# A change to a kernel

A Trainium2 kernel in raw Bass. Each change is traced through the code before it is run; then its result is given, and at the end why.

## The inputs

From the reference program:

~~~python
D_MODEL = 1024
BATCH = 1
SEQ = 1024
DEPTH = 2
CTX_LEN = 256
GRID_W = 64
N_MIXERS = 2
N_HEADS = 16
N_KV_HEADS = 4
HEAD_DIM = D_MODEL // N_HEADS
GROUP = N_HEADS // N_KV_HEADS
Q_WIDTH = N_HEADS * HEAD_DIM
KV_WIDTH = N_KV_HEADS * HEAD_DIM
WINDOW = 128
Q_BLOCK = 128
ROPE_BASE = 10000.0
AXIS_ROT = HEAD_DIM // 2
F_GROUPS = 4
N_EXPERTS = 64
TOP_K = 8
N_EXPERT_GROUPS = 8
TOPK_GROUPS = 4
EXPERT_FF = D_MODEL // 4
SHARED_FF = D_MODEL // 4
ROUTED_SCALE = 2.5
MOE_BLOCK = 128
N_ATTN_LAYERS = (DEPTH + N_MIXERS - 1) // N_MIXERS
N_FNET_LAYERS = DEPTH // N_MIXERS
DEEPNORM_ALPHA = (2.0 * DEPTH) ** 0.25
DEEPNORM_BETA = (8.0 * DEPTH) ** -0.25
LN_EPS = 1e-5
MOD_EPS = 1e-6
kernel_name = "hybrid_swa_fnet_moe_diffusion_trunk"
_drawn_inputs = setup_inputs
def setup_inputs(seed: int = 0) -> dict:
    key = jax.random.key(seed)
    ks = jax.random.split(key, 20)
    f32 = jnp.float32
    D = D_MODEL
    def nrm(k, shape, s):
        return jax.random.normal(k, shape, f32) * s
    qkv_col_scale = jnp.concatenate([jnp.ones((Q_WIDTH + KV_WIDTH,), f32),
                                     jnp.full((KV_WIDTH,), DEEPNORM_BETA, f32)])
    return {
        "x": nrm(ks[0], (BATCH, SEQ, D), 1.0),
        "c": nrm(ks[1], (BATCH, D), 1.0),
        "ctx": nrm(ks[2], (BATCH, CTX_LEN, D), 1.0),
        "c_ctx": nrm(ks[3], (D,), 1.0),
        "w_ada": nrm(ks[4], (DEPTH, D, 6 * D), D ** -0.5),
        "b_ada": nrm(ks[5], (DEPTH, 6 * D), 0.02),
        "ln_g": 1.0 + nrm(ks[6], (DEPTH, 2, D), 0.02),
        "ln_b": nrm(ks[7], (DEPTH, 2, D), 0.02),
        "attn_w_qkv": nrm(ks[8], (N_ATTN_LAYERS, D, Q_WIDTH + 2 * KV_WIDTH), D ** -0.5) * qkv_col_scale,
        "attn_w_o": nrm(ks[9], (N_ATTN_LAYERS, Q_WIDTH, D), Q_WIDTH ** -0.5 * DEEPNORM_BETA),
        "attn_sinks": nrm(ks[10], (N_ATTN_LAYERS, N_HEADS), 0.5),
        "fnet_w": nrm(ks[11], (N_FNET_LAYERS, D, D), D ** -0.5 * DEEPNORM_BETA),
        "router_w": nrm(ks[12], (DEPTH, D, N_EXPERTS), D ** -0.5),
        "router_bias": nrm(ks[13], (DEPTH, N_EXPERTS), 0.01),
        "exp_w_gate": nrm(ks[14], (DEPTH, N_EXPERTS, D, EXPERT_FF), D ** -0.5),
        "exp_w_up": nrm(ks[15], (DEPTH, N_EXPERTS, D, EXPERT_FF), D ** -0.5),
        "exp_w_down": nrm(ks[16], (DEPTH, N_EXPERTS, EXPERT_FF, D), EXPERT_FF ** -0.5 * DEEPNORM_BETA),
        "sh_w_gate": nrm(ks[17], (DEPTH, D, SHARED_FF), D ** -0.5),
        "sh_w_up": nrm(ks[18], (DEPTH, D, SHARED_FF), D ** -0.5),
        "sh_w_down": nrm(ks[19], (DEPTH, SHARED_FF, D), SHARED_FF ** -0.5 * DEEPNORM_BETA),
    }
def setup_inputs(seed=0):
    import zlib
    import numpy as np
    out = dict(_drawn_inputs(seed))
    spreads = {}
    factors = {'attn_sinks': 8.0}
    for name, (base, spread) in spreads.items():
        noise = np.random.default_rng([zlib.crc32(name.encode()), seed]).standard_normal(out[name].shape)
        drawn = base * np.exp(spread * noise) if base else spread * noise
        out[name] = __import__('jax').numpy.asarray(drawn.astype(out[name].dtype))
    for name, factor in factors.items():
        out[name] = (out[name] * factor).astype(out[name].dtype)
    return out
~~~

## The kernel

This version passes the check below. Parts that the changes do not touch are left out, as marked.

~~~python
from contextlib import ExitStack
import numpy as np
import concourse.bass as bass
from concourse import mybir
F32 = mybir.dt.float32
BF16 = mybir.dt.bfloat16
I32 = mybir.dt.int32
U32 = mybir.dt.uint32
ALU = mybir.AluOpType
ACT = mybir.ActivationFunctionType
AX = mybir.AxisListType.X
ds = bass.ds
P = 128
D = 1024
SEQ = 1024
CTX = 256
KT = D // P
NT = SEQ // P
# ... lines 19 to 23 left out
EXPERTS, TOP_K, GROUPS, TOP_GROUPS = 64, 8, 8, 4
# ... lines 25 to 33 left out
UNIT = 32
# ... lines 35 to 53 left out
    def __init__(self, eng, sem, base=0):
        self.eng, self.sem, self.base, self.n = eng, sem, base, 0
# ... lines 56 to 84 left out
    first, last = {}, {}
# ... lines 86 to 112 left out
    before = np.where(p[:, None] <= p[None, :], 0, gone)
    after = np.where(p[None, :] <= p[:, None], 0, gone)
# ... lines 115 to 135 left out
        turns, _, last = schedule(l)
# ... lines 137 to 156 left out
def trunk(nc, A, out):
# ... lines 158 to 164 left out
    with ExitStack() as whole:
# ... lines 166 to 173 left out
            def sem(name):
                made.append(nc.alloc_semaphore(name + tag))
                return made[-1]
# ... lines 177 to 183 left out
        sb, _, sem = pools(whole)
# ... lines 185 to 197 left out
        def fetch_early(sp, layer):
            if layer == 0:
                sp.dma_start(mod[:, 0:2 * D], acc_dram[:, 0]).then_inc(early_sum_in, 16)
            else:
                for j, name in enumerate(("ln_g", "ln_b")):
                    sp.dma_start(mod[:, j * D:(j + 1) * D], A[name][layer, 1:2].to_broadcast([P, D])).then_inc(early_ln_in, 16)
# ... lines 204 to 218 left out
        def normalise(dve, link, r, z, out, eps, n, mul=None, add=None, view=lambda a: a, tmp=None, before=None):
# ... lines 220 to 246 left out
        def project_qkv(kT, v, modc, mask, sink):
# ... lines 248 to 253 left out
            with ExitStack() as ctx:
# ... lines 255 to 308 left out
                def place(n):
                    i, rest = divmod(n, 2 * KT)
                    return ROUNDS[i] + divmod(rest, 2)
                with nc.Block(no_gpsimd_drain=True) as block:
                    @block.sync
                    def _(sp):
# ... lines 315 to 318 left out
                        def later_slice(n):
                            l, q, k, h = place(n)
# ... lines 321 to 326 left out
                        def keep_acc(n):
                            l, q, k, h = place(n)
# ... lines 329 to 350 left out
                        sp.dma_start(sink[:], A["attn_sinks"][0:1].to_broadcast([P, HEADS])).then_inc(first_in, 16)
# ... lines 352 to 375 left out
                    def _(dve):
# ... lines 377 to 383 left out
                        dve.tensor_copy(rows[:], silu[:].unsqueeze(3).to_broadcast([P, 2, KT, B])).then_inc(rows_done, 1)
# ... lines 385 to 405 left out
                        def rotate(s, t):
# ... lines 407 to 411 left out
                            cs = rope[:, t:t + 1, 0:HD].to_broadcast([P, n, HD])
# ... lines 413 to 417 left out
                            for half in range(2):
                                for b in range(2):
                                    last = dve.tensor_tensor(dst[:, :, half, b, :], src[:, :, half, 1 - b, :],
                                                             sn[:, :, half, b, :].to_broadcast([P, n, HD // 4]), ALU.mult)
                            link(last)
                            dve.tensor_tensor(t1[:, 0:QW], t1[:, 0:QW], t2[:, 0:QW], ALU.add)
                            twice = lambda b: b[:, QW:].rearrange("p (h d) -> p h d", d=HD).unsqueeze(2).to_broadcast([P, KV_HEADS, 2, HD])
                            dve.tensor_tensor(kr[:], twice(t1), twice(t2), ALU.add).then_inc(rope_done, 1)
                        def add_slices(s, half):
                            for n in range(begin[s, half], begin[s, half] + bursts[s, half]):
                                l, q, k, h = place(n)
# ... lines 429 to 447 left out
                        for s in range(N + 2):
# ... lines 449 to 462 left out
                            if 0 <= s - 1 < CT:
# ... lines 464 to 466 left out
                                dve.tensor_copy(kr[:], kk.unsqueeze(2).to_broadcast([P, KV_HEADS, 2, HD])).then_inc(rope_done, 1)
# ... lines 468 to 473 left out
                    def _(act):
# ... lines 475 to 477 left out
                        for n, i in enumerate((1, 0)):
                            act.activation(stage[:, i], acc[i], ACT.Copy).then_inc(staged, 1)
                        for n, to in enumerate((modc[:, 0:D], mod[:, 0:D])):
                            act.wait_ge(spread_mm, n + 1)
                            act.activation(to, flat2(psQ[:, 0:2]), ACT.Copy).then_inc(shift_done, 1)
                        def whole_rows(g):
                            act.wait_ge(sum_mm, g + 1)
                            act.activation(mod[:, (2 + g) * D:(3 + g) * D], psT[:].rearrange("p k c -> p (k c)"), ACT.Copy).then_inc(sum_done, 1)
                        for s in range(N + 2):
                            if 0 <= s - 1 < N:
# ... lines 488 to 490 left out
                                act.activation(v[:, slot], psQ[:, 2, KVW:], ACT.Copy)
                                after(act, rope_done, s - 1, 1)
                                act.activation(qk[:, QW:], psQ[:, 2, 0:KVW], ACT.Copy).then_inc(kv_done, 1)
                            if s < N:
                                act.wait_ge(uT_mm, s + 1)
                                after(act, mm_done, s, 1)
                                act.activation(uT[:], psT[:], ACT.Copy).then_inc(uT_done, 1)
                            if CT <= s - 1 < N:
                                act.activation(qk[:, 0:QW], psQ[:, 0:2].rearrange("p a b -> p (a b)"), ACT.Copy).then_inc(qk_done, 1)
                            if s >= N:
                                whole_rows(2 * (s - N))
                            if CT <= s - 2 < N:
# ... lines 503 to 505 left out
                                act.activation(qT[:], psqT[:], ACT.Copy).then_inc(qT_done, 1)
# ... lines 507 to 581 left out
        def attend(kT, v, w_o, oT, first_q, mask, sink):
# ... lines 583 to 587 left out
            with ExitStack() as ctx:
# ... lines 589 to 624 left out
                with nc.Block(no_gpsimd_drain=True) as block:
                    @block.sync
                    def _(sp):
# ... lines 628 to 636 left out
                        sp.dma_start(u_dram[DUMMY:, :].rearrange("p (h c) -> p h c", h=2),
                                     zero.unsqueeze(1).to_broadcast([P, 2, D // 2])).then_inc(zero_out, 16)
                        for l in range(DEPTH):
                            half = y_dram[l].rearrange("(n p j) (h c) -> j h p n c", p=P, j=2, h=2)
                            for h in range(2):
                                sp.dma_start(half[1, h], zero.unsqueeze(1).to_broadcast([P, YROWS // P, D // 2])).then_inc(zero_out, 16)
# ... lines 643 to 649 left out
                    def _(pool):
                        pool.memset(zero, 0.0).then_inc(zeroed, 1)
                        pool.wait_ge(zeroed, 1)
                        for n in range(2 * NT):
                            pool.wait_ge(den_done, n + 1)
                            at_least(pool, den_mm, n)
                            pool.tensor_copy(spread[:], den[:].rearrange("p (a i) -> p i a", a=2).unsqueeze(3).to_broadcast([P, 4, 2, HD])
# ... lines 657 to 716 left out
                    def _(act):
# ... lines 718 to 726 left out
                        def copy(p):
# ... lines 728 to 731 left out
                            act.activation(two[:, 512:2 * width(p)[1]], pair[p % 2][:, 512:2 * width(p)[1]], ACT.Copy).then_inc(copied_a, 1)
# ... lines 733 to 735 left out
                        def shares(n):
                            act.wait_ge(den_mm, n + 1)
                            at_least(act, o_done, n)
                            act.activation(share[:], psR[:], ACT.Copy).then_inc(share_done, 1)
# ... lines 740 to 828 left out
        def mix(layer, src, w, logits, place, moving, ids, skey, slots, small,
                hot, pad, idx, xg, own_sems, first_mm, yo_out, load_in, load_down, expert):
            with ExitStack() as ctx:
# ... lines 832 to 871 left out
                turns, _, _ = schedule(layer)
                hot_done, idx_own, idx_done = (own_sems[n] for n in ("hot_done", "idx_own", "idx_done"))
                gathered = gather_sems[layer]
                psT = ps("mixT", [P, KT, P])
                psY = ps("mixY", [P, 2, 512])
                psG = ps("mixG", [P, 2, FF])
                psR = ps("mixR", [P, 512])
                psD = ps("mixD", [P, 2, 512])
                psP, psC = psY[:, 0], psY[:, 1, 0:2 * E].rearrange("p (a e) -> p a e", a=2)
                psM = psY[:].rearrange("p a (t c) -> p (a t) c", c=P)
                lnp_in, sh_in, r_in, c_in = sem("lnp1_in"), sem("sh_w_in"), sem("r_in"), sem("c_in")
                own, hown, rown = sem("mix_own"), sem("sh_own"), sem("route_own")
                y_mm, u_done, wd_done = sem("y_mm"), sem("u2_done"), sem("sh_down_gated")
                uT_mm, uT_done, l_mm, l_done = (sem(n) for n in ("u2T_mm", "u2T_done", "l_mm", "l_done"))
                ut_done = sem("u2_blocks_done")
                g_mm, e_done, h_done = (sem(n) for n in ("g_mm", "sh_e_done", "sh_h_done"))
                hT_mm, hT_done, d_mm, yo_done = (sem(n) for n in ("hT_mm", "hT_done", "d_mm", "yo_done"))
                u_out = [sem(f"u_out{i}") for i in range(2)]
                sc_done, mask_done, cnt_mm, pos_mm, iota_done = (sem(n) for n in (
                    "r_exp", "r_mask_done", "r_cnt_mm", "r_pos_mm", "r_iota"))
                rank_done, key_mm, ids_done, cat_done, turn_mm, catT_done, ranked_mm = (sem(n) for n in (
                    "r_rank_done", "r_key_mm", "r_ids_done", "r_cat_done", "r_turn_mm", "r_catT_done", "r_ranked_mm"))
                GONE = -3.0e38
                with nc.Block(no_gpsimd_drain=True) as block:
                    @block.sync
                    def _(sp):
                        for j, name in enumerate(("ln_g", "ln_b")):
                            sp.dma_start(lnp[:, j], A[name][layer, 0:1].to_broadcast([P, D])).then_inc(lnp_in, 16)
                        sp.dma_start(wr[:], A["router_w"][layer].rearrange("(p k) n -> p k n", k=KT)).then_inc(sh_in, 16)
                        sp.dma_start(wgu[:, :, 0], A["sh_w_gate"][layer].rearrange("(p k) n -> p k n", k=KT)).then_inc(sh_in, 16)
                        sp.dma_start(wgu[:, :, 1], A["sh_w_up"][layer].rearrange("(p k) n -> p k n", k=KT)).then_inc(sh_in, 16)
                        sp.dma_start(wd[:], A["sh_w_down"][layer].rearrange("(p k) n -> p k n", k=FK)).then_inc(sh_in, 16)
                        sp.dma_start(bias[:], A["router_bias"][layer:layer + 1].to_broadcast([P, E])).then_inc(r_in, 16)
                        sp.dma_start(tri[:].bitcast(mybir.dt.uint16), A["tri"]).then_inc(r_in, 16)
                        sp.dma_start(slots[:], A["slots"]).then_inc(c_in, 16)
                        sp.dma_start(small[:], A["small"]).then_inc(c_in, 16)
                        for t in range(NT):
                            sp.wait_ge(u_done, t + 1)
                            sp.dma_start(u_dram[t * P:(t + 1) * P, :], u[:, t % 2]).then_inc(u_out[t % 2], 16)
                        for t in range(NT):
                            if t == NT - 1:
                                sp.wait_ge(ids_done, 1)
                                sp.wait_ge(y_mm, NT)
                                ex = expert(sp, ORDER[layer][0])
# ... lines 916 to 920 left out
                    def _(pool):
                        pool.iota(moving[:, :, :, 0], [[P, NT], [0, E]], base=0, channel_multiplier=0,
                                  allow_small_or_imprecise_dtypes=True)
                        pool.iota(moving[:, :, :, 1], [[0, NT], [0, E]], base=0, channel_multiplier=1,
                                  allow_small_or_imprecise_dtypes=True)
                        pool.iota(moving[:, :, :, 2], [[0, NT], [0, E]], base=1, channel_multiplier=0,
# ... lines 927 to 932 left out
                        pool.indirect_dma_start(out=xg[:, 0], out_offset=None, in_=u_dram,
                                                in_offset=bass.IndirectOffsetOnAxis(ap=idx[:, 0:1], axis=0)).then_inc(gathered[0], 16)
                    @block.vector
                    def _(dve):
                        tt, ts = dve.tensor_tensor, dve.tensor_scalar
# ... lines 938 to 952 left out
                        def hidden(t):
# ... lines 954 to 957 left out
                            link(tt(e[:], psG[:, 0], e[:], ALU.mult))
                            after(dve, hT_mm, t, 1)
                            tt(hid[:].rearrange("t (k p) -> t p k", k=FK), e[:].rearrange("t (p k) -> t p k", k=FK),
                               psG[:, 1].rearrange("t (p k) -> t p k", k=FK), ALU.mult).then_inc(h_done, 1)
                        dve.wait_ge(lnp_in, 32)
                        for t in range(NT):
                            norms(t)
                            if t == 1:
                                dve.wait_ge(sh_in, 64)
                                tt(wd[:], wd[:], gate2.unsqueeze(1).to_broadcast([P, FK, D]), ALU.mult).then_inc(wd_done, 1)
# ... lines 968 to 976 left out
                        tt(fold, ident[:, 0:E], ident[:, E:], ALU.add)
                        link(ts(sc, sc, 1.0, None, ALU.add))
                        link(dve.reciprocal(sc, sc))
                        link(tt(sel, sc, bias[:].unsqueeze(1).to_broadcast([P, NT, E]), ALU.add))
# ... lines 981 to 987 left out
                        link(tt(gs, t8[:, :, :, 0], t8[:, :, :, 1], ALU.add))
# ... lines 989 to 996 left out
                        link(tt(gm, gr, gs, ALU.is_equal))
                        link(ts(gm, gm, GONE, None, ALU.mult))
                        link(tt(sel.rearrange("p t (g e) -> p t g e", g=GROUPS), sel.rearrange("p t (g e) -> p t g e", g=GROUPS),
                                gm.unsqueeze(3).to_broadcast([P, NT, GROUPS, per]), ALU.add))
# ... lines 1001 to 1006 left out
                        link(tt(m, rep, sel, ALU.not_equal))
                        link(dve.tensor_copy(mb[:], m))
                        for t in range(NT):
                            ins = tt(cb[:, t + 1], cb[:, t], mb[:, t], ALU.add)
# ... lines 1011 to 1013 left out
                        link(tt(wt, sc, m, ALU.mult))
# ... lines 1015 to 1017 left out
                        link(tt(wt, wt, tot.unsqueeze(2).to_broadcast([P, NT, E]), ALU.mult))
# ... lines 1019 to 1021 left out
                        dve.wait_ge(cnt_mm, 1)
                        link(dve.scalar_tensor_tensor(out=key, in0=psC[:, 0], scalar=float(E), in1=slots[:, 0:E], op0=ALU.mult, op1=ALU.add))
                        link(tt(kd, key, fold, ALU.mult))
                        link(dve.tensor_reduce(keycol, kd, AX, ALU.add))
                        link(ts(gt, key, keycol, None, ALU.is_gt))
                        link(dve.tensor_reduce(rank, gt, AX, ALU.add))
                        link(tt(rank, rank, small[:, 4:5], ALU.add))
                        dve.tensor_copy(keys, keycol.to_broadcast([P, P]))
                        link(ts(perm, slots[:, 0:P], rank, None, ALU.is_equal))
                        dve.sem_inc(rank_done, 1)
                        dve.wait_ge(pos_mm, 1)
                        link(dve.scalar_tensor_tensor(out=pl, in0=psP.rearrange("p (t e) -> p t e", e=E), scalar=1.0, in1=m,
                                                      op0=ALU.add, op1=ALU.mult))
                        link(ts(pl, pl, -1.0, None, ALU.add))
                        dve.sem_inc(cat_done, 1)
                        hidden(NT - DEEP + 3)
                        dve.wait_ge(key_mm, 1)
                        dve.tensor_copy(skey[:], psC[:, 1])
                        link(dve.tensor_copy(ids[:], psC[:, 1]))
# ... lines 1041 to 1058 stand in the diff
                        link(dve.tensor_copy(moving[:, :, :, 5], rest))
                    @block.scalar
                    def _(act):
                        def move_u(t):
                            act.wait_ge(ut_done, t + 1)
                            after(act, g_mm, t, DEEP)
                            parts = ut.rearrange("p (k m r) -> p m k r", k=KT, m=P // UNIT)
                            for m in range(P // UNIT):
                                for a in range(P // UNIT):
                                    last = act.activation(uT[m * UNIT:(m + 1) * UNIT, t % DEEP, :, a * UNIT:(a + 1) * UNIT],
                                                          parts[a * UNIT:(a + 1) * UNIT, m], ACT.Copy)
                            last.then_inc(uT_done, 1)
                        def turn_u():
                            act.wait_ge(uT_mm, 1)
                            after(act, g_mm, LAST, DEEP)
                            act.activation(uT[:, LAST % DEEP], psT[:], ACT.Copy).then_inc(uT_done, 1)
                        def turn_h(t):
                            act.wait_ge(hT_mm, t + 1)
                            act.activation(hT[:, t], psR[:, 256:512], ACT.Copy).then_inc(hT_done, 1)
                        def keep(t):
                            act.wait_ge(l_mm, t + 1)
                            act.activation(logits[:, t], psR[:, 0:E], ACT.Copy).then_inc(l_done, 1)
# ... lines 1081 to 1084 left out
                        def store(t):
                            act.wait_ge(d_mm, t + 1)
                            at_least(act, yo_out[t % 2], t // 2 * 16)
                            act.activation(yo[t % 2], psD[:].rearrange("p a b -> p (a b)"), ACT.Copy).then_inc(yo_done, 1)
# ... lines 1089 to 1100 left out
                        keep(NT - 2)
                        store(1)
                        turn_u()
                        turn_h(a - 1)
                        store(2)
                        keep(NT - 1)
                        act.wait_ge(l_done, NT)
                        act.activation(sc, logits[:], ACT.Exp, scale=-1.0).then_inc(sc_done, 1)
                        gates(a)
                        store(3)
                        turn_h(a)
                        gates(a + 1)
                        store(4)
                        turn_h(a + 1)
                        gates(a + 2)
                        store(5)
                        turn_h(a + 2)
                        gates(a + 3)
                        store(6)
                        act.wait_ge(turn_mm, 1)
                        act.activation(catT.rearrange("p t c -> p (t c)"), psT[:].rearrange("p t c -> p (t c)"), ACT.Copy).then_inc(catT_done, 1)
                        turn_h(a + 3)
                        store(7)
                    @block.tensor
                    def _(pe):
                        def mixed(t):
                            if t >= 1:
                                pe.wait_ge(own, 9 * (t - 1) + 1)
                            for c in range(2):
                                for k in range(KT):
                                    last = pe.matmul(psY[:, c], src[:, k, t * P:(t + 1) * P], w[:, k, c * 512:(c + 1) * 512],
                                                     start=k == 0, stop=k == KT - 1)
                            last.then_inc(y_mm, 1)
                        def turn_u(t):
                            pe.wait_ge(u_done, t + 1)
                            for k in range(KT):
                                last = pe.transpose(psT[:, k], u[:, t % 2, k * P:(k + 1) * P], ident[:])
                            last.then_inc(uT_mm, 1)
                        def turn_h(t):
                            pe.wait_ge(h_done, t + 1)
                            at_least(pe, l_done, t + DEEP - 1 if t < NT - DEEP - 1 else t + DEEP if t < NT - DEEP else NT)
                            for k in range(FK):
                                last = pe.transpose(psR[:, 256 + k * P:256 + (k + 1) * P], hid[:, k * P:(k + 1) * P], ident[:])
                            last.then_inc(hT_mm, 1)
                        def gate_up(t):
                            after(pe, h_done, t, 1)
                            for k in range(KT):
                                last = pe.matmul(psG[:], uT[:, t % DEEP, k], wgu[:, k], start=k == 0, stop=k == KT - 1)
                            last.then_inc(g_mm, 1)
# ... lines 1150 to 1166 left out
                        for t in range(NT):
# ... lines 1168 to 1172 left out
                            if t >= DEEP:
                                gate_up(t - DEEP)
# ... lines 1175 to 1184 left out
                        gate_up(a)
                        down(3)
                        turn_h(a)
                        gate_up(a + 1)
                        down(4)
                        turn_h(a + 1)
                        gate_up(a + 2)
# ... lines 1192 to 1197 left out
                        gate_up(a + 3)
# ... lines 1199 to 1208 left out
                        for t in range(NT):
                            last = pe.matmul(psM[:, t], catT[:, t], perm, start=True, stop=True)
                        last.then_inc(ranked_mm, 1)
                        pe.wait_ge(iota_done, 1)
                        pe.wait_ge(hot_done, 1)
                        for t in range(NT):
                            for _, rr, p, n in pieces(turns[0]):
                                last = pe.matmul(psG[p:p + n, 0, 0:3], hot[:, 0, t, p:p + n], moving[:, t, rr, 0:3],
# ... lines 1217 to 1219 left out
        def experts(layer, place, moving, ids, skey, ring, slots, small, w_in, wd_in, load_in, load_down, expert, spent,
                    hot, pad, idx, xg, yo, own_sems, yo_out, early_sums, early_tiles, early_norm):
            gathered, added = gather_sems[layer], scatter_sems[layer]
# ... lines 1223 to 1227 left out
            with ExitStack() as ctx:
# ... lines 1229 to 1258 left out
                HAND, AHEAD, SPLIT, Q = 2, 4, 5, P // UNIT
# ... lines 1260 to 1262 left out
                    elif b >= HAND:
                        eng.wait_ge(blocks_done, b - HAND + 1)
                    elif b >= 0:
                        eng.wait_ge(X_mm, b + 1)
                def columns_ready(eng, b):
                    if isinstance(b, int) and HAND <= b < T:
                        eng.wait_ge(moved, b - HAND + 1)
                    else:
                        n = b + 1 if isinstance(b, int) and b < HAND else b - T + 1 + HAND
                        eng.wait_ge(xT_a, n)
                        eng.wait_ge(xT_d, n)
                def row(eng, g, c, hi):
                    return eng.value_load(table[0:1, ds(g * 4 + c, 1)], min_val=0, max_val=hi)
                def blocks(eng):
                    return eng.value_load(total[0:1, 0:1], min_val=1, max_val=BLOCKS - 1)
                with nc.Block(no_gpsimd_drain=True) as block:
                    @block.sync
                    def _(sp):
                        sp.dma_start(caps[:], A["caps"][layer:layer + 1].to_broadcast([P, E])).then_inc(caps_in, 16)
# ... lines 1282 to 1287 stand in the diff
                            ex = expert(sp, ORDER[layer][s])
                            sp.wait_ge(g_mm, last_turn[s - RING] + 1)
                            load_in(sp, ex, s % RING)
                            sp.wait_ge(d_mm, last_turn[s - RING] + 2)
                            load_down(sp, ex, s % RING)
                            if s == 40:
                                sp.wait_ge(yo_out[0], 16 * (NT // 2))
                                fetch_early(sp, layer)
                            if s == 24:
                                sp.wait_ge(rows_done, 1)
                                sp.dma_start(table_dram, rowi[:]).then_inc(rows_out, 16)
                                sp.wait_ge(rows_out, 16)
                                sp.dma_start(table[:], table_dram.rearrange("(o b) c -> o (b c)", o=1)).then_inc(table_in, 16)
                        sp.wait_ge(table_in, 16)
                        with sp.Fori(0, blocks(sp)) as i:
                            ex, free = row(sp, i, 2, E - 1), row(sp, i, 3, 1023)
                            sp.wait_ge(d_mm, free)
                            settle(sp, waited)
                            load_in(sp, ex, E % RING)
# ... lines 1307 to 1309 left out
                        if layer == 0:
                            for j, name in enumerate(("ln_g", "ln_b")):
                                sp.dma_start(early_norm[:, j], A[name][layer, 1:2].to_broadcast([P, D])).then_inc(norm_in, 16)
# ... lines 1313 to 1316 left out
                        sp.wait_ge(gathered[GP], (GB + 1 + n) * 16)
                        sp.sem_inc(all_added, 1)
                    @block.gpsimd
                    def _(pool):
                        pool.iota(ks[:], [[P, 8]], base=0, channel_multiplier=0,
                                  allow_small_or_imprecise_dtypes=True).then_inc(ks_done, 1)
                        def gather(b, par, lag):
# ... lines 1324 to 1327 left out
                            pool.indirect_dma_start(out=xg[:, par], out_offset=None, in_=u_dram,
                                                    in_offset=bass.IndirectOffsetOnAxis(ap=idx[:, par:par + 1], axis=0),
                                                    bounds_check=SEQ - 1, oob_is_err=False
                                                    ).then_inc(gathered[par], 16)
# ... lines 1332 to 1354 left out
                    def _(dve):
                        def onehot(b, par):
                            after(dve, idx_mm, b, 2)
                            for _, r, start, at, n in turns[b]:
                                last = dve.tensor_tensor(hot[:, par, :, at:at + n], place[:, :, r:r + 1].to_broadcast([P, NT, n]),
                                                         slots[:, start:start + n].unsqueeze(1).to_broadcast([P, NT, n]), ALU.is_equal)
                            last.then_inc(hot_done, 1)
                        def onehot_over(b, g, lag):
                            r, start = row(dve, g, 0, E - 1), row(dve, g, 1, SEQ)
                            after(dve, idx_mm, b, lag)
                            dve.tensor_tensor(hot[:, GP], place[:, :, ds(r, 1)].to_broadcast([P, NT, P]),
                                              slots[:, ds(start, P)].unsqueeze(1).to_broadcast([P, NT, P]),
                                              ALU.is_equal).then_inc(hot_done, 1)
                        def indices(b, par, lag):
                            link = Links(dve, idx_own, 2 if isinstance(b, int) and b == 0 else b * 4 + 1)
                            dve.wait_ge(idx_mm, b + 1)
                            rows_read(dve, b - lag)
                            link(dve.tensor_copy(pick[:], psI[:, 0:6]))
                            dve.tensor_reduce(w_all[:, ds(b, 1)], pick[:, 3:6], AX, ALU.add)
                            dve.tensor_reduce(pad[:, 0:1], pick[:, 0:2], AX, ALU.add)
                            link(dve.tensor_scalar(pad[:, 1:2], pick[:, 2:3], small[:, 1:2], small[:, 0:1], ALU.mult, ALU.add))
                            link(dve.tensor_tensor(idx_all[:, ds(b, 1)], pad[:, 0:1], pad[:, 1:2], ALU.add))
                            if isinstance(b, int) and b == 0:
                                return
                            link(dve.tensor_tensor(idx[:, par:par + 1], pad[:, 0:1], pad[:, 1:2], ALU.add))
                            assert link.n == 4
                            dve.sem_inc(idx_done, 1)
# ... lines 1382 to 1385 left out
                        def turn_blocks(b, par):
                            dve.wait_ge(gathered[par], 16 * (b // 2 + 1))
# ... lines 1388 to 1429 left out
                        def overflow():
                            link = Links(dve, gen_own)
                            tt, ts, stt = dve.tensor_tensor, dve.tensor_scalar, dve.scalar_tensor_tensor
# ... lines 1433 to 1435 left out
                            link(tt(over[:], skey[:], idf[:], ALU.subtract))
                            link(stt(out=over[:], in0=over[:], scalar=1.0 / E, in1=caps[:], op0=ALU.mult, op1=ALU.subtract))
                            link(tt(cmp8, over[:].unsqueeze(2).to_broadcast([P, E, 8]),
                                    ks[:].unsqueeze(1).to_broadcast([P, E, 8]), ALU.is_gt))
                            link(dve.tensor_reduce(nblk[:], cmp8, AX, ALU.add))
                            link(dve.memset(le[:], 0.0))
                            link(dve.tensor_tensor_scan(pend[:], nblk[:], le[:], 0.0, ALU.add, ALU.add))
                            link(ts(le[:], pend[:], small[:, 2:3], None, ALU.is_le))
                            link(tt(lep[:], le[:], pend[:], ALU.mult))
                            link(dve.tensor_reduce(rb[:], le[:], AX, ALU.add))
                            link(dve.tensor_reduce(kb[:], lep[:], AX, ALU.max))
                            link(tt(kb[:], small[:, 2:3], kb[:], ALU.subtract))
                            link(ts(sel[:], slots[:, 0:E], rb[:], None, ALU.is_equal))
                            link(tt(lep[:], sel[:], caps[:], ALU.mult))
                            link(dve.tensor_reduce(capb[:], lep[:], AX, ALU.add))
                            link(tt(lep[:], sel[:], idf[:], ALU.mult))
                            link(dve.tensor_reduce(rowf[:, 2:3], lep[:], AX, ALU.add))
                            link(ts(past[:], rb[:], float(E), float(SEQ), ALU.is_ge, ALU.mult))
                            link(stt(out=capb[:], in0=kb[:], scalar=float(P), in1=capb[:], op0=ALU.mult, op1=ALU.add))
                            link(tt(capb[:], capb[:], past[:], ALU.max))
                            link(ts(rowf[:, 1:2], capb[:], float(SEQ), None, ALU.min))
                            link(ts(rowf[:, 0:1], rb[:], float(E - 1), None, ALU.min))
                            link(dve.tensor_copy(rowf[:, 3:4], small[:, 5 + layer:6 + layer]))
                            link(dve.tensor_copy(rowi[:], rowf[:]))
                            link(ts(total[:], pend[0:1, E - 1:E], 1.0, None, ALU.max))
# ... lines 1461 to 1474 stand in the diff
                        for b in range(1, T):
                            par = b % 2
                            if b == 9:
                                overflow()
                            if b + AHEAD < T:
                                onehot(b + AHEAD, par)
                            elif b + AHEAD == T:
                                dve.wait_ge(table_in, 16)
                                onehot_over(T, 0, 2)
                            if b + 2 < T:
                                turn_blocks(b + 2, par)
                            hidden(b, par, 2)
                            if b + 1 == T:
                                rows(T, 1 - par, 2)
                            if b + AHEAD <= T:
                                indices(b + AHEAD, par, 2)
                            targets(b - 1, 1 - par, max(0, b - 2) * 16)
                            weigh(b - 1, 1 - par, max(0, b - 2) * 16)
                        targets(T - 1, 1 - GP, (T - 2) * 16)
                        weigh(T - 1, 1 - GP, (T - 2) * 16)
                        with dve.Fori(0, blocks(dve)) as i:
                            onehot_over(T + 1 + i, i + 1, 1)
                            hidden_over(T + i, i)
                            indices(T + 1 + i, GP, 1)
# ... lines 1499 to 1503 left out
                    def _(act):
                        def move(b, par):
# ... lines 1506 to 1508 left out
                            for m in range(Q):
                                for a in range(Q):
                                    last = act.activation(xT[m * UNIT:(m + 1) * UNIT, par, :, a * UNIT:(a + 1) * UNIT],
                                                          parts[a * UNIT:(a + 1) * UNIT, m], ACT.Copy)
                            last.then_inc(moved, 1)
                        def rows(b, par, lag):
                            rows_read(act, b)
                            after(act, g_mm, b, lag)
                            act.activation(xT[:, par, KT // 2:], psX[:, KT // 2:], ACT.Copy).then_inc(xT_a, 1)
# ... lines 1518 to 1521 left out
                        def turned(b):
                            act.wait_ge(H_mm, b + 1)
                            act.wait_ge(d_mm, b + 1)
                            act.activation(hT[:], psH[:, 0:FF], ACT.Copy).then_inc(hT_done, 1)
# ... lines 1526 to 1545 left out
                    def _(pe):
                        def index(b, par):
                            pe.wait_ge(hot_done, b + 1)
                            if b >= 1:
                                pe.wait_ge(idx_own, 3 if b == 1 else b * 4 - 2)
                            for t in range(NT):
                                for _, r, p, m in pieces(turns[b]):
                                    last = pe.matmul(psI[p:p + m, 0:6], hot[:, par, t, p:p + m], moving[:, t, r, :],
                                                     start=t == 0, stop=t == NT - 1)
                            last.then_inc(idx_mm, 1)
                        def index_over(b, g):
# ... lines 1557 to 1559 left out
                            for t in range(NT):
                                last = pe.matmul(psI[:, 0:6], hot[:, GP, t], moving[:, t, ds(r, 1), :].rearrange("p a c -> p (a c)"),
                                                 start=t == 0, stop=t == NT - 1)
                            last.then_inc(idx_mm, 1)
                        def turn_rows(b, par, landed_at):
                            pe.wait_ge(gathered[par], landed_at)
# ... lines 1566 to 1572 left out
                        def gate_up(b, par, some):
                            if some[0] == 0:
                                for s, _, _, _, _ in turns[b]:
                                    if first[s] == b:
                                        pe.wait_ge(w_in[s % RING], 32 * (s // RING + 1))
                                columns_ready(pe, b)
                                after(pe, h_done, b, 2)
                            for k in some:
                                for s, _, p, m in pieces(turns[b]):
                                    last = pe.matmul(psG[par][p:p + m], xT[:, par, k, p:p + m], ring[s % RING][:, 0:2, k * FF:(k + 1) * FF],
                                                     start=k == 0, stop=k == KT - 1)
                            if some[-1] == KT - 1:
                                last.then_inc(g_mm, 1)
# ... lines 1586 to 1609 left out
                            for c in range(2):
                                for k in range(FK):
                                    for s, _, p, m in pieces(turns[b]):
                                        last = pe.matmul(psD[p:p + m, c], hT[:, k * P + p:k * P + p + m],
                                                         ring[s % RING][:, 2, k * D + c * 512:k * D + (c + 1) * 512],
                                                         start=k == 0, stop=k == FK - 1)
                            last.then_inc(d_mm, 1)
                        def down_over(b, i):
                            pe.wait_ge(wd_in[E % RING], 16 * (E // RING + 1) + 16 * i)
                            pe.wait_ge(hT_done, b + 1)
                            pe.wait_ge(y_done, b)
                            for c, sem_c in enumerate((left_mm, d_mm)):
                                for k in range(FK):
                                    last = pe.matmul(psD[:, c], hT[:, k * P:(k + 1) * P],
                                                     ring[E % RING][:, 2, k * D + c * 512:k * D + (c + 1) * 512],
                                                     start=k == 0, stop=k == FK - 1)
                                last.then_inc(sem_c, 1)
                        pe.sem_inc(d_mm, 1)
                        index(0, 0)
# ... lines 1629 to 1637 stand in the diff
                            gate_up(b, par, range(SPLIT))
                            turn_hidden(b - 1, 1 - par)
                            gate_up(b, par, range(SPLIT, KT))
                            if b + 1 == T:
                                turn_rows(T, 1 - par, (T // 2 + 1) * 16)
                            if b + AHEAD < T:
                                index(b + AHEAD, par)
                            elif b + AHEAD == T:
                                pe.wait_ge(table_in, 16)
                                index_over(T, 0)
                            down(b - 1)
                        turn_hidden(T - 1, 1 - GP)
                        down(T - 1)
                        with pe.Fori(0, blocks(pe)) as i:
                            gate_up_over(T + i, i)
                            index_over(T + 1 + i, i + 1)
                            turn_hidden(T + i, GP)
                            down_over(T + i, i)
                            turn_rows(T + 1 + i, GP, (GB + 2 + i) * 16)
        def finish(layer, y, held):
            SLOTS, Z = 3, 3
            with ExitStack() as ctx:
# ... lines 1660 to 1670 left out
                with nc.Block(no_gpsimd_drain=True) as block:
# ... lines 1672 to 1724 left out
                    def _(act):
                        for t in range(NT):
# ... lines 1727 to 1729 left out
                            act.activation(dead[:, t % 2], zt, ACT.Copy, accum_out=sm[:, at]).then_inc(sum_own, 1)
                            act.wait_ge(sum_own, t + 1)
                            act.activation(nmean[:, at], sm[:, at], ACT.Copy, scale=-1.0 / D).then_inc(mean_done, 1)
# ... lines 1733 to 1742 left out
        def fourier(layer, fT, w_f, y, held, lnp):
# ... lines 1744 to 1749 left out
            with ExitStack() as ctx:
# ... lines 1751 to 1784 left out
                with nc.Block(no_gpsimd_drain=True) as block:
# ... lines 1786 to 1837 left out
                    def _(dve):
                        tt, stt = dve.tensor_tensor, dve.scalar_tensor_tensor
                        halved = ident[:].rearrange("p (r j) -> p r j", j=2)
                        tt(pairs[:], halved[:, :, 0], halved[:, :, 1], ALU.add).then_inc(paired, 1)
                        dve.wait_ge(ln_in, 32)
                        def fold(k):
# ... lines 1844 to 1846 left out
                            tt(pm[:, m], u[:, 2 * j % 3], u[:, (2 * j + 1) % 3], ALU.subtract if m else ALU.add).then_inc(folded, 1)
# ... lines 1848 to 1886 left out
                    def _(act):
                        def columns():
# ... lines 1889 to 1891 left out
                            act.activation(shiftL[:].rearrange("p (j c) -> p j c", j=2), at[:, 0:2], ACT.Copy, scale=float(SEQ))
                            act.activation(scaleT[:].rearrange("p (j c) -> p j c", j=2), at[:, 2:4], ACT.Identity, bias=ones[:, 0:1]).then_inc(col_done, 1)
                            act.wait_ge(col_done, 1)
                            for b in range(KT):
                                last = act.activation(featS[:, b], feat[:, b % 2], ACT.Copy, scale=scaleT[:, b:b + 1])
                            last.then_inc(col_done, 1)
                        def rows(q):
                            act.wait_ge(row_mm, q + 1)
                            if q == 0:
                                act.activation(first, rowacc[0], ACT.Copy).then_inc(staged, 1)
# ... lines 1902 to 1904 left out
                            else:
                                act.activation(stage[:, q - 1], rowacc[q], ACT.Copy).then_inc(staged, 1)
# ... lines 1907 to 1909 left out
                        def spread(q):
                            act.wait_ge(m_out, 32)
                            act.dma_start(mod[:, q * WIDE:(q + 1) * WIDE], row_dram[q - 1:q].to_broadcast([P, WIDE])).then_inc(m_in, 16)
                        def mean(i):
# ... lines 1914 to 1917 left out
                            act.activation(us, xs, ACT.Copy, accum_out=sm[:, at]).then_inc(u_own, 1)
                            act.wait_ge(u_own, 3 * i + 1)
                            act.activation(nmean[:, at], sm[:, at], ACT.Copy, scale=-1.0 / D).then_inc(u_own, 1)
                            act.wait_ge(u_own, 3 * i + 2)
                            act.activation(us, xs, ACT.Square, bias=nmean[:, at], accum_out=ss[:, at]).then_inc(u_asked, 1)
                        def normal(i):
                            at = slice(i, i + 1)
                            act.wait_ge(u_ready, i + 1)
                            act.activation(nb[:, at], nmean[:, at], ACT.Copy, scale=rstd[:, at]).then_inc(u_own, 1)
                            act.wait_ge(u_own, 3 * i + 3)
                            act.activation(u[:, i % 3], x[:, TURN[i]], ACT.Identity, scale=rstd[:, at], bias=nb[:, at]).then_inc(u_made, 1)
                        def turned(k):
                            act.wait_ge(T_mm, k + 1)
                            at_least(act, feat_mm, 2 * (k - 1))
                            act.activation(uT[k % 2], psT, ACT.Copy).then_inc(uT_done, 1)
                        def features(k):
                            for c in range(2):
                                act.wait_ge(feat_mm, 2 * k + c + 1)
                                act.activation(F[:, k, c * 512:(c + 1) * 512], psF[:, c], ACT.Copy).then_inc(F_done, 1)
# ... lines 1937 to 1960 left out
                        act.activation(ny[:, 0:512:2], ne[:, 0:FGW], ACT.Copy).then_inc(ny_done, 1)
                        act.activation(ny[:, 1:512:2], no, ACT.Copy).then_inc(ny_done, 1)
                        act.activation(ny[:, 512:SEQ:2], ne[:, FGW:0:-1], ACT.Copy).then_inc(ny_done, 1)
                        act.activation(ny[:, 513:SEQ:2], no[:, ::-1], ACT.Copy).then_inc(ny_done, 1)
                        for g in range(FG):
                            act.wait_ge(B_mm, g + 1)
                            at_least(act, used, g - 1)
                            act.activation(Bs[:, g % 2, :, 0:FGW], banks[:, 3 * (g % 2) + 2].rearrange("p (a k) -> p a k", a=2), ACT.Copy).then_inc(Bs_done, 1)
# ... lines 1969 to 2054 left out
        def moe(layer, src, w, logits, early_sums, early_tiles, early_norm=None):
            with ExitStack() as ctx:
                sb, _, sem = pools(ctx)
                place = sb("place", [P, NT, EXPERTS])
                moving = sb("moving", [P, NT, EXPERTS, 6], BF16)
# ... lines 2060 to 2063 left out
                hot = mod[:, 2 * D:3 * D].bitcast(BF16).rearrange("p (a t c) -> p a t c", a=2, t=NT)
# ... lines 2065 to 2084 left out
                mix(layer, src, w[:], logits, place, moving, ids, skey, slots, small,
                    hot, pad, idx, xg, own_sems, first_mm, yo_out, load_in, load_down, expert)
                more = sb("ring", [P, RING - 2, 3, KT * FF])
                ring += [more[:, i] for i in range(RING - 2)]
                experts(layer, place, moving, ids, skey, ring, slots, small, w_in, wd_in, load_in, load_down, expert, logits[:],
                        hot, pad, idx, xg, yo, own_sems, yo_out, early_sums, early_tiles, early_norm)
# ... lines 2091 to 2124 left out
~~~

## The check

Each version is built for the chip and then run in the instruction-level simulator with its race detector on. The run must end, and the outputs must be finite and agree with the reference within bounds. A version can fail by a data race, a semaphore race, a deadlock, NaN or inf, wrong values, a read of memory that it has not written, or a refusal by the build. The simulator fills memory that was never written with NaN and refuses most reads of bytes that still belong to an earlier tile.

## Change 1, to the kernel above

~~~diff
--- before.py
+++ after.py
@@ -1041,18 +1041,18 @@
                         link(ts(ids[:], ids[:], E - 1, None, ALU.bitwise_and))
                         dve.sem_inc(ids_done, 1)
                         dve.wait_ge(ranked_mm, 1)
-                        link(dve.tensor_copy(place[:], psM[:, :, 0:E]))
                         for _, rr, begin, at, n in turns[0]:
-                            last = tt(hot[:, 0, :, at:at + n], place[:, :, rr:rr + 1].to_broadcast([P, NT, n]),
+                            last = tt(hot[:, 0, :, at:at + n], psM[:, :, rr:rr + 1].to_broadcast([P, NT, n]),
                                       slots[:, begin:begin + n].unsqueeze(1).to_broadcast([P, NT, n]), ALU.is_equal)
                         last.then_inc(hot_done, 1)
-                        dve.tensor_copy(moving[:, :, :, 3], psM[:, :, E:])
+                        dve.tensor_copy(place[:], psM[:, :, 0:E])
                         link0 = Links(dve, idx_own)
                         dve.wait_ge(first_mm, 1)
                         dve.tensor_reduce(pad[:, 0:1], psG[:, 0, 0:2], AX, ALU.add)
                         link0(ts(pad[:, 1:2], psG[:, 0, 2:3], small[:, 1:2], small[:, 0:1], ALU.mult, ALU.add))
                         link0(tt(idx[:, 0:1], pad[:, 0:1], pad[:, 1:2], ALU.add))
                         dve.sem_inc(idx_done, 1)
+                        link(dve.tensor_copy(moving[:, :, :, 3], psM[:, :, E:]))
                         link(tt(rest, psM[:, :, E:], moving[:, :, :, 3], ALU.subtract))
                         link(dve.tensor_copy(moving[:, :, :, 4], rest))
                         link(tt(rest, rest, moving[:, :, :, 4], ALU.subtract))
@@ -1282,6 +1282,8 @@
                         sp.wait_ge(yo_out[1], 16 * (NT // 2))
                         for s in range(1, RING):
                             ex = expert(sp, ORDER[layer][s])
+                            if s == 2:
+                                sp.wait_ge(gathered[1], 16)
                             load_in(sp, ex, s)
                             load_down(sp, ex, s)
                         for s in range(RING, E):
@@ -1461,14 +1463,14 @@
                             dve.sem_inc(rows_done, 1)
                         onehot(1, 1)
                         indices(0, 0, 2)
+                        indices(1, 1, 2)
                         onehot(2, 0)
-                        indices(1, 1, 2)
                         rows(0, 0, 2)
                         indices(2, 0, 2)
                         onehot(3, 1)
+                        onehot(4, 0)
                         rows(1, 1, 2)
                         indices(3, 1, 2)
-                        onehot(4, 0)
                         turn_blocks(2, 0)
                         indices(4, 0, 2)
                         hidden(0, 0, 2)
@@ -1629,9 +1631,10 @@
                         index(1, 1)
                         turn_rows(0, 0, 16)
                         index(2, 0)
-                        gate_up(0, 0, range(KT))
+                        gate_up(0, 0, range(SPLIT))
+                        index(3, 1)
                         turn_rows(1, 1, 16)
-                        index(3, 1)
+                        gate_up(0, 0, range(SPLIT, KT))
                         index(4, 0)
                         for b in range(1, T):
                             par = b % 2
~~~

### Trace

1. The hunks, in order.
- mix, vector: the `place` copy moves below the `hot` one-hots, which now read `psM[:, :, rr:rr + 1]` in PSUM. The copy to `moving[..., 3]` moves below the index work and becomes a `link(...)`.
- experts, sync: at `s == 2`, `sp.wait_ge(gathered[1], 16)` before `load_in(sp, ex, 2)`.
- experts, vector: `indices(1, 1, 2)` goes before `onehot(2, 0)`; `onehot(4, 0)` goes before `rows(1, 1, 2)` and `indices(3, 1, 2)`.
- experts, tensor: `gate_up(0, ...)` is split at SPLIT = 5, with `index(3, 1)` and `turn_rows(1, 1, 16)` between the halves.

2. Operands of the new one-hot: `psM` is PSUM fp32, `slots` is SBUF, output `hot` is SBUF. That is one tensor input from PSUM, which the Trainium skill's PSUM page allows. The values equal those formerly copied into `place`. `dve.wait_ge(ranked_mm, 1)` stands before them, so the matmuls into `psM` are complete. `psM` is a view of `psY`; after `ranked_mm` the printed tensor code writes `psG` only. Closed.

3. Does anything read `place` early? `place` is next read by `onehot(1, 1)` in experts, a later block. The copy is now unlinked, as `moving[..., 3]` was. Its bytes must be complete before `onehot(1, 1)`; the block end and the later `link` waits stand between. Closed by the block boundary, as far as printed lines show.

4. Who reads `moving[..., 3]`? First-index matmuls take `moving[:, t, rr, 0:3]`, so columns 3 to 5 are not read there. The following `tt(rest, psM[:, :, E:], moving[:, :, :, 3], ALU.subtract)` reads the copy straight after it. A same-engine read-after-write needs a semaphore, per the VectorE page; the `link(...)` supplies it. Does an added link upset a count? `link` in this vector block is the mix one, on semaphore `own` or `rown`. Its construction is left out. `pe.wait_ge(own, 9 * (t - 1) + 1)` counts `own` for the norms, whose links all precede the new one; an added late increment cannot make an earlier wait pass. `link0` on `idx_own` remains two links and `assert link.n == 4` is in experts. Closed.

5. `first_mm` order: tensor waits `hot_done` 1, then reads `hot[:, 0]`. `last.then_inc(hot_done, 1)` is on the last piece only; for the multi-piece case vector order is as before. Closed.

6. The tensor queue in experts: gate_up(0) k 0..4, index(3, 1), turn_rows(1, 1, 16), gate_up(0) k 5..7, index(4, 0).
index(3, 1) waits `hot_done` 4 and `idx_own` 3·4−2 = 10. Vector: `onehot(3, 1)` makes `hot_done` 4 and waits `idx_mm` by `after(dve, idx_mm, 3, 2)`, i.e. index(1) done. idx_own 10 needs indices(2) begun: its link base is 2·4+1 = 9, so its first link, after the `pick` copy, gives 10. Vector reaches that after rows(0), needing turn_rows(0), which tensor issued earlier. No cycle.

7. index(4, 0) waits `hot_done` 5 and `idx_own` 14, the first link of indices(3), base 13. Vector's `onehot(4, 0)` waits idx_mm for b = 2, index(2) done earlier. Then `rows(1, 1, 2)` waits tensor's turn_rows(1), which precedes index(4), and `after(act, g_mm, b, lag)` with b = 1, lag 2 asks nothing. indices(3) waits `idx_mm` 4 from index(3). No cycle.

8. The moved `indices(1, 1, 2)`: it waits `idx_mm` 2, index(1), which needs `hot_done` 2 and `idx_own` 3. indices(0) has base 2, its `pick` link gives 3. index(1) precedes turn_rows(0) in tensor. `onehot(2, 0)` waits index(0). index(2, 0) needs `idx_own` 6, from indices(1)'s first link at base 5. Fine. `rows_read(dve, -1)` asks nothing under the printed branches.

9. The sync wait: gathered[1] reaches 16 when the gather for b = 1 lands. That gather needs indices(1), then index(1), then onehot(1), plus `idx_own` 3; none needs ring slot 2. gate_up(0) may wait a `w_in` for such a slot, but index(1) and turn_rows(0) are ahead of it in the tensor queue. Can other increments meet the wait? A second gather on parity 1, for b = 3, needs indices(3), whose `rows_read(dve, 1)` waits `X_mm` 2; turn_rows(1) itself waits `gathered[1]` 16, so the first gather has landed. No ambiguity and no cycle. The gather body's own waits are partly left out, but its order is unchanged.

10. Does the open accumulation in `psG[0]` survive the interleaving? Its two halves of 256 fp32 columns fill one 2 KiB bank per partition, so `psI` and `psX` cannot share that bank. Their start flags clear bits only in their own banks. The declarations of `psG`, `psI` and `psX` are left out, but `range(SPLIT)` in the loop similarly leaves the group open. In the split call, `some` = 0..4 performs the waits and `some` = 5..7 ends with 7 = KT−1, giving one `g_mm` increment.

11. Do `psX` or `xT` lose data? gate_up(0) has waited `xT_a` and `xT_d` 1 by `columns_ready`, so both engines have finished reading `psX` for block 0 before turn_rows(1) overwrites it. rows(1) writes `xT[:, 1]`, while the second half of gate_up(0) reads `xT[:, 0]`. Distinct halves; closed.

12. Buffer reuse with the moved calls: `onehot(4, 0)` overwrites `hot[:, 0]` only after `idx_mm` 3, which is index(2). indices(3) writes `idx[:, 1]` only after `X_mm` 2, when gather(1) has finished. indices(0) contributes three links, 2 to 5, which is the base of indices(1); the order 0, 1, 2, 3, 4 is kept. Closed.

13. No fault was found. The riskiest accesses are the `moving[..., 3]` read, closed by its new `link`, and the `gathered[1]` wait, closed by `index(1, 1)` standing before any weight wait. The forecast is a pass; the remaining doubt lies in left-out helper lines.

Verdict before the run: it passes the check (chance of passing: 85 in 100).

### Result

The version passed the check.

## Why change 1 passed

A near version failed with a data race:

~~~text
PsumBankConflict: PSUM bank conflict (core 0): Activation READ(mixY_7) and the earlier DVE READ(mixY_7) both use PSUM bank 2, partitions 0-31, and nothing orders them: the earlier instruction is DVE instruction #835 and engine Activation is only synchronized with DVE instructions through #833.
Prior Instruction I-5599 : DVE TensorCopy out=[dt.float32@place_6_set:[[512, 128], [1, 512]]] in=[dt.float32@mixY_7_set:[[1024, 128], [128, 8], [1, 64]]] 
[cut]
~~~

From that version to this one:

~~~diff
--- before.py
+++ after.py
@@ -892,5 +892,4 @@
                 rank_done, key_mm, ids_done, cat_done, turn_mm, catT_done, ranked_mm = (sem(n) for n in (
                     "r_rank_done", "r_key_mm", "r_ids_done", "r_cat_done", "r_turn_mm", "r_catT_done", "r_ranked_mm"))
-                part_done = sem("r_weight_part_done")
                 GONE = -3.0e38
                 with nc.Block(no_gpsimd_drain=True) as block:
@@ -1054,5 +1053,5 @@
                         link0(tt(idx[:, 0:1], pad[:, 0:1], pad[:, 1:2], ALU.add))
                         dve.sem_inc(idx_done, 1)
-                        dve.wait_ge(part_done, 1)
+                        link(dve.tensor_copy(moving[:, :, :, 3], psM[:, :, E:]))
                         link(tt(rest, psM[:, :, E:], moving[:, :, :, 3], ALU.subtract))
                         link(dve.tensor_copy(moving[:, :, :, 4], rest))
@@ -1122,6 +1121,4 @@
                         act.activation(catT.rearrange("p t c -> p (t c)"), psT[:].rearrange("p t c -> p (t c)"), ACT.Copy).then_inc(catT_done, 1)
                         turn_h(a + 3)
-                        act.wait_ge(ranked_mm, 1)
-                        act.activation(moving[:, :, :, 3], psM[:, :, E:], ACT.Copy).then_inc(part_done, 1)
                         store(7)
                     @block.tensor
~~~

The most exposed place is the PSUM view `psM`, which the vector engine now reads several times: the one-hots, `dve.tensor_copy(place[:], psM[:, :, 0:E])` and the `rest` subtraction. The bank stays conflict-free because `link(dve.tensor_copy(moving[:, :, :, 3], psM[:, :, E:]))` puts the weight read on that engine too. No printed scalar-engine line after `ranked_mm` touches `psY` or `psM`. The same `link` covers the read-after-write into `rest`, and `ranked_mm` covers the tensor engine's writes.

The near version gave that read to the scalar engine: `act.wait_ge(ranked_mm, 1)`, then an ACT copy of `psM[:, :, E:]`. That wait orders it after the matmuls, but not after the vector engine's `place` copy. The vector engine waited on `part_done` just before the subtraction, too late to hold back its earlier `place` copy. The message names that pair, both reading `mixY_7` in bank 2: I-5599 writes `place`, and Activation is synchronized with DVE only through #833, not #835.

The rule is in the message and in the Trainium skill's PSUM page: two engines on one bank and quadrant collide, reads against reads included, even at disjoint columns.

On a chip. No chip run of this version is shown, and a pass in the simulator leaves that open.

The trace in hindsight. The forecast was right. Steps 2 and 4 decided the mix part: matmuls finished by `ranked_mm`, and the `moving` read closed by its `link`. No conclusion is false here, but step 7 quotes the scalar engine's `after(act, g_mm, b, lag)` for the vector engine's `rows`, whose body is left out. The counts hold: 10 for index(3), 14 for index(4), 6 for index(2).

A gap remains: step 2 checks `psM` only against tensor writes, and no step asks whether the scalar engine reads that bank beside the vector engine, which is the near version's fault.

The result settles, for the simulator, the open doubts over the tensor queue order, the `gathered[1]` wait and the split accumulation. Steps 4, 8, 9 and 10 rested partly on left-out lines: the construction of `link`, a branch of `rows_read`, the gather body and the bank declarations.

To carry over. When a PSUM read is moved or handed to another engine, list every engine's accesses to that bank, reads and disjoint columns included, and find a wait between each cross-engine pair. A wait on the producing matmul does not order two readers.
